# A change to a kernel

A Trainium2 kernel in raw Bass. Each change is traced through the code before it is run; then its result is given, and at the end why.

## The inputs

From the reference program:

~~~python
D_MODEL = 1024
BATCH = 1
SEQ = 256
DEPTH = 1
MLA_HEADS = 8
MLA_Q_RANK = 384
MLA_KV_RANK = 256
MLA_NOPE = 64
MLA_ROPE = 32
MLA_V = 64
MLA_SCALE = 1.0 / math.sqrt(MLA_NOPE + MLA_ROPE)
ROPE_THETA = 10000.0
FOX_HEADS = 8
FOX_DIM = 64
FOX_SCALE = 1.0 / math.sqrt(FOX_DIM)
D_FF = 2816
CONV_WIDTH = 3
BLOCK_Q = 128
EPS = 1e-6
N_ADA = 6
IN_SPLITS = (
    MLA_Q_RANK,
    MLA_KV_RANK,
    MLA_ROPE,
    FOX_HEADS * FOX_DIM,
    FOX_HEADS * FOX_DIM,
    FOX_HEADS * FOX_DIM,
    FOX_HEADS,
    D_MODEL,
    D_MODEL,
)
D_IN = sum(IN_SPLITS)
IN_OFFSETS = tuple(int(v) for v in np.cumsum(IN_SPLITS)[:-1])
D_MIX = D_MODEL
D_CONV = D_MIX // 2
D_ATTN = D_MIX - D_CONV
CONV_GROUPS = 8
HEAD_DIM = 64
V_DIM = 2 * HEAD_DIM
N_HEADS = D_ATTN // V_DIM
Q_WIDTH = N_HEADS * 2 * HEAD_DIM
D_IN_2 = 3 * D_CONV + 2 * Q_WIDTH + N_HEADS * V_DIM
Q_BLOCK = 128
N_EXPERT_GROUPS = 4
EXPERTS_PER_GROUP = 8
TOP_K = 2
D_EXPERT = D_MODEL // 2
_drawn_inputs = setup_inputs
def setup_inputs(seed=0):
    out = dict(first_inputs(seed))
    for name, value in second_inputs(seed + 1).items():
        if name != "x":
            out[name + "_2"] = value
    return out
def setup_inputs(seed=0):
    import zlib
    import numpy as np
    out = dict(_drawn_inputs(seed))
    spreads = {}
    factors = {'q_norm_g': 3.365,
     'kv_norm_g': 2.671,
     'conv_b': 3.641,
     'q_norm_g_2': 2.728,
     'k_norm_g_2': 3.502,
     'lambda_k2_2': 3.998,
     'conv_out_g_2': 11.115,
     'attn_subln_g_2': 12.358,
     'ffn_norm_g_2': 5.17}
    for name, (base, spread) in spreads.items():
        noise = np.random.default_rng([zlib.crc32(name.encode()), seed]).standard_normal(out[name].shape)
        drawn = base * np.exp(spread * noise) if base else spread * noise
        out[name] = __import__('jax').numpy.asarray(drawn.astype(out[name].dtype))
    for name, factor in factors.items():
        out[name] = (out[name] * factor).astype(out[name].dtype)
    return out
~~~

## The kernel

This version passes the check below. Parts that the changes do not touch are left out, as marked.

~~~python
import math
from contextlib import ExitStack
import numpy as np
import concourse.bass as bass
from concourse import mybir
F32 = mybir.dt.float32
F32R = mybir.dt.float32r
I32 = mybir.dt.int32
ALU = mybir.AluOpType
ACT = mybir.ActivationFunctionType
AX_X = mybir.AxisListType.X
P = 128
SEQ = 256
TT = SEQ // P
# ... lines 15 to 41 left out
FIRST_BANKS = (3, 1, 6, 7)
# ... lines 43 to 45 left out
Y_PASS = 4 * PAIRS + 2
# ... lines 47 to 151 left out
def two_pi_parts():
    parts, rest = [], 2 * math.pi
    for _ in range(3):
# ... lines 155 to 159 left out
def build(nc, t, out):
    ctx = ExitStack()
    sems = {}
    def S(name):
        if name not in sems:
            sems[name] = ctx.enter_context(nc.semaphore(name))
        return sems[name]
    def sb(name, shape, dt=F32):
        return ctx.enter_context(nc.sbuf_tensor(name, shape, dt))
    with ctx:
        ps = ctx.enter_context(nc.psum_tensor("ps", [P, 8, 512], F32))
# ... lines 171 to 210 left out
        ident = sb("ident", [P, P])
        tri_ones = sb("tri_ones", [P, 2 * P])
        tri, ones = tri_ones[:, 0:P], tri_ones[:, P:2 * P]
# ... lines 214 to 294 left out
        lsel, oh1, oh2, etmp, l2 = (rt(TT, EPG) for _ in range(5))
        m1, m2, wm, w1, w2 = (rt(TT) for _ in range(5))
# ... lines 297 to 314 left out
        hnH = aH[:, 0:8, :].rearrange("p a b -> p (a b)").rearrange("p (t d) -> p t d", t=TT)
        hnL = aL[:, 0:8, :].rearrange("p a b -> p (a b)").rearrange("p (t d) -> p t d", t=TT)
# ... lines 317 to 324 left out
        items, n_chunk, base_loaded, _ = dense_items()
# ... lines 326 to 360 left out
        def _(sp):
# ... lines 362 to 412 left out
            for i in range(6):
                tt, cs = i % 2, (slice(0, 512), slice(512, 768), slice(768, 1024))[i // 2]
                sp.wait_ge(S("y_sum"), n * Y_PASS + max(i - 1, 0))
# ... lines 416 to 418 left out
        def _(pool):
# ... lines 420 to 427 left out
            link(nc.gpsimd.memset(ident[:], 0.0))
            link(nc.gpsimd.affine_select(out=ident[:], in_=ident[:], compare_op=ALU.not_equal, fill=1.0, base=0,
# ... lines 430 to 473 left out
        def _(act):
# ... lines 475 to 786 left out
            for i in range(4):
# ... lines 788 to 790 left out
                nc.scalar.activation(hnH[:, tt, cs], ps[:, 4 + 2 * tt + hf, :], ACT.Copy).then_inc(S("hn_high"), 1)
                nc.scalar.activation(y_tok[tt][:, cs], ps[:, 4 + 2 * tt + hf, :], ACT.Copy).then_inc(S("y_sum"), 1)
            act.wait_ge(S("y_sum"), 4)
# ... lines 794 to 797 left out
            def gather_out(turn, i, bank):
                act.wait_ge(S("gathered"), turn * 4 + (i + 1))
                for kk in range(2):
                    g2 = ROW["ffn_g2"] + 2 * i + kk
                    ins = nc.scalar.activation(xg[:, 2 * i + kk, :], ps[:, bank, SEQ * kk:SEQ * kk + SEQ], ACT.Copy,
# ... lines 803 to 813 left out
            with act.Fori(0, n) as p:
                for i in range(4):
                    gather_out(p * TURNS, i, FIRST_BANKS[i])
# ... lines 817 to 859 left out
        def _(pe):
            def mm(o_, l, r, start, stop):
                return nc.tensor.matmul(o_, l, r, start=start, stop=stop, skip_group_check=True)
            def chunk(name, ci, xh, xl, by_token, banks=None, first=True, last=True, ready=None, between=None):
# ... lines 864 to 869 left out
                for kk in range(kn):
                    k = k0 + kk
                    if kk and between is not None:
# ... lines 873 to 875 left out
                    st, sp_ = first and k == 0, last and k == it["kn"] - 1
                    h = wh[:, c % CHUNKS, kk * n:(kk + 1) * n]
                    l = wl[:, c % CHUNKS, kk * n:(kk + 1) * n]
                    if by_token:
                        for tt in range(TT):
                            ts = slice(tt * P, tt * P + P)
                            o_ = ps[:, b0 + tt, 0:n]
                            mm(o_, xh[:, k, ts], h, st, False)
                            mm(o_, xl[:, k, ts], h, False, False)
                            ins = mm(o_, xh[:, k, ts], l, False, sp_)
                    else:
                        for m in range(n // P):
                            cs = slice(m * P, m * P + P)
                            o_ = ps[:, b0 + m // 2, 256 * (m % 2):256 * (m % 2) + 256]
                            mm(o_, h[:, cs], xh[:, k, :], st and m % 2 == 0, False)
                            mm(o_, h[:, cs], xl[:, k, :], False, False)
                            ins = mm(o_, l[:, cs], xh[:, k, :], False, sp_)
                ins.then_inc(S("chunk_used"), 1)
            def linear(name, xh, xl, by_token, banks=None, first=True, last=True, ready=None):
                for ci in range(len(IT[name]["chunks"])):
                    chunk(name, ci, xh, xl, by_token, banks, first, last, ready)
            def ada_part(third, i):
# ... lines 898 to 900 left out
                for kk in range(2):
                    k = 2 * i + kk
                    for q in range(4):
                        ins = mm(ps[32 * q:32 * q + 1, 7, :], cact[:, k:k + 1], w[:, kk, 512 * q:512 * q + 512],
                                 k == 0, k == KD - 1)
                ins.then_inc(S("ada_used"), 1)
            def ada_cols(name, c0):
# ... lines 908 to 910 left out
                for kk in range(it["kn"]):
                    k = it["srcs"][0][1] + kk
                    n = it["n"] // 4
                    for q in range(4):
                        ins = mm(ps[32 * q:32 * q + 1, 7, c0:c0 + n], cact[:, k:k + 1], w[:, kk, n * q:n * q + n],
                                 k == 0, k == KD - 1)
                ins.then_inc(S("ada_used"), 1)
            def turn_cols(i, c0, n):
                pe.wait_ge(S("ada_row"), i)
                for c in range(c0, c0 + n, P):
                    ins = nc.tensor.transpose(ps[:, 6, c:c + P], ada_row[:, c:c + P], ident[:])
                ins.then_inc(S("ada_turned"), 1)
            def ada_turn(n):
                pe.wait_ge(S("ada_row"), n)
                for s in range(4):
                    ins = nc.tensor.transpose(ps[:, 6, s * P:s * P + P], ada_row[:, s * P:s * P + P], ident[:])
                ins.then_inc(S("ada_turned"), 1)
            def norm_totals(n, bank, k0=0, k1=KD):
                rows_n = 2 if n == 2 else 1
                for k in range(k0, k1):
                    pe.wait_ge(S("norm_sq"), SQ_BASE[n] + k + 1)
                    for tt in range(TT):
                        ins = mm(ps[:, bank, rows_n * tt:rows_n * tt + rows_n], n_sq[:, k, tt * P:tt * P + P],
                                 gain_sq[:, k, :] if n == 2 else ones[:, 0:1], k == 0 and tt == 0, k == KD - 1)
                if k1 == KD:
                    ins.then_inc(S("norm_sum"), 1)
            def norm_spread(ready, count, src, bank, c0=0):
                pe.wait_ge(S(ready), count)
                for tt in range(TT):
                    ins = mm(ps[:, bank, c0 + tt * P:c0 + tt * P + P], src[:, tt:tt + 1].to_broadcast([P, P]), ident[:],
# ... lines 941 to 944 left out
            for k in range(KD):
                ins = mm(ps[:, 2 + k // 4, P * (k % 4):P * (k % 4) + P], cact[:, k:k + 1].to_broadcast([P, P]), ident[:],
# ... lines 947 to 953 left out
            def keep_warm(n):
                for _ in range(n):
                    mm(ps[:, IT["cq"]["acc"], 0:P], ones, ident[:], True, True)
# ... lines 957 to 977 left out
            for j in range(5):
                for tt in range(TT):
                    src = cqkv[:, tt, j * P:j * P + P]
                    ins = nc.tensor.transpose(ps[:, 4 + j // 2, 256 * (j % 2) + P * tt:256 * (j % 2) + P * tt + P], src, ident[:])
# ... lines 982 to 989 left out
            mm(ps[:, 6, 264:272], ones, logf[:, 0, :], False, False)
# ... lines 991 to 1007 left out
            for i in range(4):
                for src, bank, sem, free in ((q_tok, 4, "q_turned", "qT_out"), (k_tok, 6, "k_turned", "kT_out")):
                    if i >= 2:
                        pe.wait_ge(S(free), i - 1)
                    for hh in range(2):
                        for tt in range(TT):
                            c0 = 256 * hh + P * tt
                            ins = nc.tensor.transpose(ps[0:QK, bank + i % 2, c0:c0 + P], src[:, tt, 2 * i + hh, :], ident[:])
                    ins.then_inc(S(sem), 1)
            def fox_scores(a):
                if a >= 2:
                    pe.wait_ge(S("att_in"), a)
                for tt, (c0, n) in enumerate(((0, P), (P, 2 * P))):
# ... lines 1021 to 1023 left out
                    for i in range(2):
                        r = slice(64 * i, 64 * i + HEADS)
                        ins = mm(ps[:, 2 + i, c0:c0 + n], ident[r, 64 * i + a + i:64 * i + a + i + 1].to_broadcast([HEADS, P]),
# ... lines 1027 to 1038 left out
            def turn(a):
# ... lines 1040 to 1042 left out
                for i, c0 in enumerate((0, P, 2 * P)):
                    ins = nc.tensor.transpose(ps[:, 4, i * P:i * P + P], prob_of(a)[:, c0:c0 + P], ident[:])
# ... lines 1045 to 1096 left out
            for m in range(4):
                o_ = ps[:, it["acc"] + m // 2, 256 * (m % 2):256 * (m % 2) + 256]
                for kk in range(2):
                    h = wh[:, c % CHUNKS, kk * it["n"] + m * P:kk * it["n"] + m * P + P]
                    l = wl[:, c % CHUNKS, kk * it["n"] + m * P:kk * it["n"] + m * P + P]
                    mm(o_, h, hH[:, 6 + kk, :], False, False)
                    mm(o_, h, hL[:, 6 + kk, :], False, False)
                    ins = mm(o_, l, hH[:, 6 + kk, :], False, kk == 1)
# ... lines 1105 to 1127 left out
            for m in range(KD):
                o_ = ps[:, 4 + m // 2, 256 * (m % 2):256 * (m % 2) + 256]
                for kk in range(2):
                    h = wh[:, (it["c0"] + kk) % CHUNKS, m * P:m * P + P]
                    l = wl[:, (it["c0"] + kk) % CHUNKS, m * P:m * P + P]
                    mm(o_, h, aH[:, 8 + kk, :], False, False)
                    mm(o_, h, aL[:, 8 + kk, :], False, False)
                    ins = mm(o_, l, aH[:, 8 + kk, :], False, kk == 1)
# ... lines 1136 to 1155 left out
            def turn_in(src, bank, sem):
                for i in range(2):
                    for hh in range(2):
                        for tt in range(TT):
                            h = 2 * i + hh
                            ins = nc.tensor.transpose(ps[:, bank + i, 256 * hh + P * tt:256 * hh + P * tt + P],
                                                      src[:, tt, h * P:h * P + P], ident[:])
# ... lines 1163 to 1166 left out
            mm(ps[:, 0, 0:2], ones, lam[:, 0:2], True, True).then_inc(S("lam_steps"), 1)
# ... lines 1168 to 1184 left out
            def turn2(h):
# ... lines 1186 to 1188 left out
                for i, c0 in enumerate((0, P, 2 * P)):
                    ins = nc.tensor.transpose(ps[:, 4, i * P:i * P + P], prob_of(N1 + 2 * h)[:, c0:c0 + P], ident[:])
                ins.then_inc(S("diff_turned"), 1)
            def turn_o2(h):
# ... lines 1193 to 1195 left out
                for tt in range(TT):
                    ins = nc.tensor.transpose(ps[:, 5 - h % 2, P * tt:P * tt + P], o2[:, tt, h * P:h * P + P], ident[:])
# ... lines 1198 to 1221 left out
            pe.wait_ge(S("cg_out"), 2)
            chunk("bg", 0, hH, hL, False)
            values2(1)
            scores2(3)
            chunk("bg", 1, hH, hL, False)
            turn2(2)
            turn_o2(0)
            chunk("bg", 2, hH, hL, False)
            values2(2)
            turn2(3)
            chunk("bg", 3, hH, hL, False)
            values2(3)
            turn_o2(1)
            pe.wait_ge(S("att_in"), N1 + N2)
            it = IT["w2o_attn"]
            c = it["c0"]
            pe.wait_ge(S("chunk_low"), c + 1)
            pe.wait_ge(S("mix_low"), 1)
            for m in (4, 5, 6, 7, 0, 1, 2, 3):
                if m == 0:
                    pe.wait_ge(S("cy_ready"), 2)
                cs = slice(m * P, m * P + P)
                o_ = ps[:, m // 2, 256 * (m % 2):256 * (m % 2) + 256]
                mm(o_, wh[:, c % CHUNKS, cs], aH[:, 4, :], m % 2 == 0, False)
                mm(o_, wh[:, c % CHUNKS, cs], aL[:, 4, :], False, False)
                ins = mm(o_, wl[:, c % CHUNKS, cs], aH[:, 4, :], False, False)
            ins.then_inc(S("chunk_used"), 1)
            o_in = ("mix_low", [1, 2, 3, 4])
            turn_o2(2)
            chunk("w2o_attn", 1, aH[:, 4:8], aL[:, 4:8], False, 0, True, False, o_in)
            pe.wait_ge(S("cv_sq"), 1)
            pe.wait_ge(S("o2_out"), 3)
            for tt in range(TT):
                for m in range(4):
                    c0 = 8 * tt + 2 * m
                    ins = mm(ps[:, 6, c0:c0 + 2], csq[:, m, tt * P:tt * P + P], half_ind[:], tt == 0 and m == 0, True)
            ins.then_inc(S("cv_sum"), 1)
            turn_o2(3)
            chunk("w2o_attn", 2, aH[:, 4:8], aL[:, 4:8], False, 0, True, False, o_in)
            pe.wait_ge(S("cv_rstd"), 1)
            for m in range(4):
                for tt in range(TT):
                    for g in range(2):
                        c0 = 8 * tt + 2 * m + g
                        ins = mm(ps[64 * g:64 * g + 64, 6 + m // 2, 256 * (m % 2) + P * tt:256 * (m % 2) + P * tt + P],
                                 rstd[:, c0:c0 + 1].to_broadcast([P, 64]), ident[:], tt == 0 and m % 2 == 0, True)
            ins.then_inc(S("cv_bc"), 1)
            chunk("w2o_attn", 3, aH[:, 4:8], aL[:, 4:8], False, 0, True, False, o_in)
            for ci in range(3):
                chunk("w2o_conv", ci, aH, aL, False, 0, False, True, ("mix_low", [5, 6, 7, 8]))
            def router(k):
                pe.wait_ge(S("xT_ready"), XT_BASE[4] + max(k + 1, 2))
                for tt in range(TT):
                    ins = mm(lg[:, tt, :], xT[:, k, tt * P:tt * P + P], wr[:, k, :], k == 0 and tt == 0, k == KD - 1)
                return ins
            def turn_res(i):
                hf, tt = divmod(i, 2)
                for j in range(4):
                    ins = nc.tensor.transpose(ps[:, 4 + 2 * tt + hf, j * P:j * P + P],
                                              xT[:, 4 * hf + j, tt * P:tt * P + P], ident[:])
                ins.then_inc(S("res_turned"), 1)
            pe.wait_ge(S("router_scaled"), 1)
            pe.wait_ge(S("mixF"), 4)
            it = IT["w2o_conv"]
            c = it["c0"] + 3
            pe.wait_ge(S("chunk_low"), c + 1)
            pe.wait_ge(S("mix_low"), 8)
            for m in range(KD):
                cs = slice(m * P, m * P + P)
                o_ = ps[:, m // 2, 256 * (m % 2):256 * (m % 2) + 256]
                mm(o_, wh[:, c % CHUNKS, cs], aH[:, 3, :], False, False)
                mm(o_, wh[:, c % CHUNKS, cs], aL[:, 3, :], False, False)
                ins = mm(o_, wl[:, c % CHUNKS, cs], aH[:, 3, :], False, True)
                if m % 2:
                    ins.then_inc(S("chunk_used" if m == KD - 1 else "w2o_bank"), 1)
                if m in (3, 5):
                    router(m - 3)
                    router(m - 2)
            for k in range(4, KD):
                ins = router(k)
# ... lines 1302 to 1307 stand in the diff
            mm(ps[:, 2, 32:64], ones_r, s0, False, False)
# ... lines 1309 to 1323 stand in the diff
                    mm(ps[:, 5, 256:259], pick[:, tt, P * r:P * r + P], comb[:, tt, pair, :], tt == 0, tt == TT - 1)
                for tt in range(TT):
                    ins = nc.tensor.transpose(ps[:, 5, P * tt:P * tt + P], pick[:, tt, P * r:P * r + P], ident[:])
                ins.then_inc(S("pick_turned"), 1)
            def gate_or_up(p, part, q):
                for half in range(2):
                    u = PER_PAIR * q + 2 * part + half
                    pe.wait_ge(*unit_loaded(u, p))
                    w = unit(u)
                    for kk in range(4):
                        k = 4 * half + kk
                        if part == 0 and q % 2 == 0 and k % 2 == 0:
                            pe.wait_ge(S("xg_out"), p * (4 * TURNS) + (2 * q + k // 2 + 1))
                        for j in range(2):
                            c0 = 64 * (2 * (q % 2) + j)
                            ins = mm(ps[64 * j:64 * j + 64, part, :], xg[:, k, c0:c0 + 64],
                                     w[:, 2048 * j + 512 * kk:2048 * j + 512 * kk + 512], k == 0, k == KD - 1)
                    ins.then_inc(S("unit_used"), 1)
            def put(tt, c0, n, bank):
                mm(ps[:, bank, 0:n], pickT[:, P * tt:P * tt + P], eH[:, c0:c0 + n], True, False)
                mm(ps[:, bank, 0:n], pickT[:, P * tt:P * tt + P], eL[:, c0:c0 + n], False, True).then_inc(S("e_put"), 1)
            pe.wait_ge(S("npass_ready"), 1)
# ... lines 1346 to 1355 stand in the diff
                    y_sum = p * Y_PASS + 4 * q
                    filled = q % 2 and q < PAIRS - 1
                    gate_or_up(p, 0, q)
                    if q == 0:
                        pe.wait_ge(S("sel"), 2)
                        slots_of(0, 0, 0)
                    gate_or_up(p, 1, q)
                    def put_last(half):
                        for i in (range(0, 2), range(2, 4))[half]:
                            hf, tt = divmod(i, 2)
                            put(tt, 512 * hf, 512, (3, 4, 6, 7)[i])
                    if q:
                        pe.wait_ge(S("e_low"), p * E_PASS + 2 * q)
                        pe.wait_ge(S("pickT_out"), pair)
                        if q >= 2:
                            pe.wait_ge(S("y_sum"), y_sum)
                        put_last(0)
                        if filled:
                            put_last(1)
                    pe.wait_ge(S("e_act"), pair + 1)
                    for f in range(4):
                        ins = nc.tensor.transpose(ps[:, 2, f * P:f * P + P], eact[:, f * P:f * P + P], ident[:])
                    ins.then_inc(S("e_turned"), 1)
                    if q and not filled:
                        put_last(1)
                    if filled:
                        pe.wait_ge(S("pickT_out"), pair + 1)
                        pe.wait_ge(S("pick_half"), turn * 2 + 2)
                        slots_of(parity, 0, q + 1)
                        for i in range(2):
                            pe.wait_ge(S("y_sum"), y_sum + (i + 3))
                            gather(parity, i, 6 + i)
                    for hf in range(2):
                        u = PER_PAIR * q + 4 + hf
                        if hf == 0:
                            pe.wait_ge(S("e_actT"), pair + 1)
                        if q:
                            pe.wait_ge(S("y_sum"), y_sum + (hf + 1))
                        if u == PER_PASS - 1:
                            break
                        pe.wait_ge(*unit_loaded(u, p))
                        w = unit(u)
                        for k in range(4):
                            for j in range(2):
                                ins = mm(ps[64 * j:64 * j + 64, 3 + hf, :], eactT[:, k, 64 * j:64 * j + 64],
                                         w[:, 2048 * j + 512 * k:2048 * j + 512 * k + 512], k == 0, k == 3)
                        ins.then_inc(S("unit_used"), 1)
                        if q % 2 == 0 and hf == 0:
                            pe.wait_ge(S("pickT_out"), pair + 1)
                            slots_of((q // 2) % 2, 1, q + 1)
                        if filled:
                            pe.wait_ge(S("xg_out"), turn * 4 + (hf + 1))
                            gather(parity, 2 + hf, 6 + hf)
                for quarter in range(2):
                    if quarter == 0:
                        pe.wait_ge(*unit_loaded(PER_PASS - 1, p))
                    else:
                        pe.wait_ge(S("quarter_loaded"), p * 16 + 16)
                    w = unit(PER_PASS - 1)[:, 2048 * quarter:2048 * quarter + 2048]
                    for k in range(4):
                        for j in range(2):
                            ins = mm(ps[64 * j:64 * j + 64, 4 - 2 * quarter, 0:256], eactT[:, k, 64 * j:64 * j + 64],
                                     w[:, 1024 * j + 256 * k:1024 * j + 256 * k + 256], k == 0, k == 3)
                    ins.then_inc(S("unit_used" if quarter else "quarter_done"), 1)
                    if quarter == 0:
                        pe.wait_ge(S("e_low"), p * E_PASS + (2 * PAIRS - 1))
                        pe.wait_ge(S("pickT_out"), p * PAIRS + PAIRS)
                        for tt in range(TT):
                            put(tt, 0, 512, tt)
                pe.wait_ge(S("y_sum"), p * Y_PASS + (4 * PAIRS))
                for quarter in range(2):
                    pe.wait_ge(S("e_low"), p * E_PASS + (2 * PAIRS + quarter))
                    for tt in range(TT):
                        put(tt, 512 + 256 * quarter, 256, (6, 7, 3, 5)[2 * quarter + tt])
                pe.wait_ge(S("y_sum"), p * Y_PASS + (Y_PASS + 4))
        @block.vector
        def _(dve):
            chain = [0]
            V = nc.vector
            def link(ins):
# ... lines 1436 to 1450 left out
            def norm_mean(n, count, bank):
                rows_n = 2 if n == 2 else 1
                dve.wait_ge(S("norm_sum"), count)
                cols = ps[:, bank, 0:rows_n * TT].rearrange("p (t r) -> p r t", t=TT)
# ... lines 1455 to 1919 left out
                                ps[:, IT["cg"]["acc"] + i, :].rearrange("p (a b) -> p a b", a=2),
                                cz[:, 2 * i:2 * i + 2, :], ALU.mult).then_inc(S("cg_out"), 1)
            logits_in(N1 + 4)
            logits_in(N1 + 5)
            mean_o2(0)
            split("bg", 2, 3)
            scale_o2(0)
            diffs(2)
            logits_in(N1 + 6)
            logits_in(N1 + 7)
            mean_o2(1)
            split("bg", 3)
            scale_o2(1)
            diffs(3)
            taps(1)
            low_o2(0)
            split("w2o_attn", 0, 1)
            taps(2)
            done("bg")
            for i in range(2):
                v = cy[:, 2 * i:2 * i + 2, :]
                V.tensor_tensor(v, v, ps[:, IT["bg"]["acc"] + i, :].rearrange("p (a b) -> p a b", a=2), ALU.mult)\
                    .then_inc(S("cy_ready"), 1)
            mean_o2(2)
            split("w2o_attn", 1, 2)
            low_o2(1)
            scale_o2(2)
            mean_o2(3)
            split("w2o_attn", 2, 3)
            low_o2(2)
            scale_o2(3)
            dve.wait_ge(S("cv_sum"), 1)
            mean_sq_of(ms, ps[:, 6, :], 8, D_CONV // 8, "cv_ms")
            split("w2o_attn", 3)
            low_o2(3)
            split("w2o_conv", 0, 2)
            dve.wait_ge(S("cv_bc"), 1)
            for m in range(4):
                V.scalar_tensor_tensor(out=cy[:, m, :], in0=cy[:, m, :],
                                       scalar=colT[:, ROW["conv_out_g2"] + m:ROW["conv_out_g2"] + m + 1],
                                       in1=ps[:, 6 + m // 2, 256 * (m % 2):256 * (m % 2) + 256],
                                       op0=ALU.mult, op1=ALU.mult).then_inc(S("mixF"), 1)
            for m in range(4):
                dve.wait_ge(S("mix_high"), N_HEADS2 + m + 1)
                V.tensor_tensor(aL[:, m, :], cy[:, m, :], aH[:, m, :].bitcast(F32), ALU.subtract).then_inc(S("mix_low"), 1)
            split("w2o_conv", 2)
            V.tensor_copy(eL[:, 640:640 + 2 * P], tri_ones[:]).then_inc(S("mixF"), 1)
            for m in range(KD):
                if m == KD - 2:
                    done("w2o_conv")
                elif m % 2 == 0:
                    dve.wait_ge(S("w2o_bank"), m // 2 + 1)
                V.tensor_tensor(xT[:, m, :], ps[:, m // 2, 256 * (m % 2):256 * (m % 2) + 256], xT[:, m, :], ALU.add)\
                    .then_inc(S("xT_ready"), 1)
            def low_tokens(i):
                hf, tt = divmod(i, 2)
                cs = slice(512 * hf, 512 * hf + 512)
                dve.wait_ge(S("hn_high"), i + 1)
                dve.wait_ge(S("y_sum"), i + 1)
                V.tensor_tensor(hnL[:, tt, cs], y_tok[tt][:, cs], hnH[:, tt, cs].bitcast(F32), ALU.subtract)\
                    .then_inc(S("hn_low"), 1)
            gl = lg[:, :, 0:GROUPS]
            def wide(v, n):
                return v.unsqueeze(2).to_broadcast([P, TT, n])
            dve.wait_ge(S("logits"), 1)
            link(V.tensor_reduce(gmax, gl, AX_X, ALU.max))
            link(V.tensor_tensor(gtmp, gl, wide(gmax, GROUPS), ALU.is_equal))
            link(V.tensor_tensor(gtmp, gtmp, desc[:, 0:GROUPS].unsqueeze(1).to_broadcast([P, TT, GROUPS]), ALU.mult))
            link(V.tensor_reduce(wm, gtmp, AX_X, ALU.max))
            link(V.tensor_tensor(goh, gtmp, wide(wm, GROUPS), ALU.is_equal))
            gw = goh.unsqueeze(3).to_broadcast([P, TT, GROUPS, EPG])
            link(V.tensor_tensor(gprod, lg[:, :, GROUPS:LG].rearrange("p t (g e) -> p t g e", g=GROUPS), gw, ALU.mult))
            link(V.tensor_reduce(lsel, gprod.rearrange("p t g e -> p t e g"), AX_X, ALU.add))
            link(V.tensor_tensor(beats, lsel.unsqueeze(2).to_broadcast([P, TT, EPG, EPG]),
                                 lsel.unsqueeze(3).to_broadcast([P, TT, EPG, EPG]), ALU.is_gt))
            link(V.tensor_tensor(beats, beats, later[:].unsqueeze(1).to_broadcast([P, TT, EPG, EPG]), ALU.mult))
            V.tensor_reduce(lost, beats, AX_X, ALU.add)
            link(V.tensor_reduce(kept, beats.rearrange("p t a b -> p t b a"), AX_X, ALU.add))
            link(V.scalar_tensor_tensor(out=lost, in0=lost, scalar=float(EPG - 2), in1=kept, op0=ALU.add, op1=ALU.subtract))
            desc_b = desc[:].unsqueeze(1).to_broadcast([P, TT, EPG])
# ... lines 2000 to 2007 stand in the diff
                                      sel[:, tt].rearrange("p g e -> p (g e)").bitcast(F32), ALU.mult)
            link(ins)
            link(V.tensor_reduce(npass_f[0:1, 0:1], ps[0:1, 2, 64:96], AX_X, ALU.max))
            link(V.tensor_scalar(npass[0:1, 1:2], npass_f[0:1, 0:1], float(CAP - 1), None, ALU.add))
            V.tensor_scalar(npass[0:1, 0:1], npass[0:1, 1:2], int(math.log2(CAP)), None, ALU.arith_shift_right)\
                .then_inc(S("npass_ready"), 1)
            def pick_tokens(e0, parity):
                for tt in range(TT):
                    V.tensor_tensor(pick_in[parity][:, tt, :].rearrange("p (e s) -> p e s", e=PER_IT),
                                    slot_no[:].unsqueeze(1).to_broadcast([P, PER_IT, CAP]),
# ... lines 2018 to 2024 stand in the diff
            V.scalar_tensor_tensor(out=oh1, in0=lost, scalar=2.0, in1=desc_b, op0=ALU.add, op1=ALU.is_equal)
            link(V.scalar_tensor_tensor(out=oh2, in0=lost, scalar=1.0, in1=desc_b, op0=ALU.add, op1=ALU.is_equal))
            V.tensor_reduce(m1, lsel, AX_X, ALU.max)
            link(V.tensor_tensor(l2, oh2, lsel, ALU.mult))
            link(V.tensor_reduce(m2, l2, AX_X, ALU.add))
            V.tensor_tensor(ed, m2, m1, ALU.subtract).then_inc(S("e_shift"), 1)
            dve.wait_ge(S("norm_rstd"), 5)
            for tt in range(TT):
                V.tensor_copy(comb[:, tt, :, 2], rstd[:, tt:tt + 1].to_broadcast([P, PAIRS]))
            dve.wait_ge(S("g_exp"), 1)
            link(V.tensor_reduce(gsum, gexp, AX_X, ALU.add))
            link(V.reciprocal(ggate, gsum))
            link(V.tensor_tensor(ggate, ggate, rstd[:, 0:TT], ALU.mult))
            dve.wait_ge(S("e_exp"), 1)
            link(V.tensor_scalar(w1, ed_e, 1.0, None, ALU.add))
            link(V.reciprocal(w1, w1))
            link(V.tensor_tensor(w2, ed_e, w1, ALU.mult))
            V.tensor_tensor(oh1, oh1, wide(w1, EPG), ALU.mult)
            link(V.tensor_tensor(oh2, oh2, wide(w2, EPG), ALU.mult))
            link(V.tensor_tensor(oh1, oh1, oh2, ALU.add))
            link(V.tensor_tensor(oh1, oh1, wide(ggate, EPG), ALU.mult))
            for tt in range(TT):
                ins = V.tensor_tensor(comb[:, tt].rearrange("p (g a) c -> p g a c", g=GROUPS)[:, :, :, 0:2],
                                      oh1[:, tt].rearrange("p (a c) -> p a c", c=2).unsqueeze(1)
                                      .to_broadcast([P, GROUPS, EPG // 2, 2]),
                                      goh[:, tt].unsqueeze(2).unsqueeze(3).to_broadcast([P, GROUPS, EPG // 2, 2]), ALU.mult)
            ins.then_inc(S("sel"), 1)
            dve.wait_ge(S("y_sum"), 4)
            dve.wait_ge(S("npass_ready"), 1)
            n = dve.value_load(npass[0:1, 0:1], min_val=1, max_val=SEQ // CAP)
            with dve.Fori(0, n) as p:
                def add_put(at, tt, c0, n, bank):
                    v = y_tok[tt][:, c0:c0 + n]
                    dve.wait_ge(S("e_put"), p * Y_PASS + (at + 1))
                    dve.wait_ge(S("y_sum"), p * Y_PASS + (at + 1))
                    V.tensor_tensor(v, v, ps[:, bank, 0:n], ALU.add).then_inc(S("y_sum"), 1)
                def low_out(at, c0, n, bank):
                    dve.wait_ge(S("e_high"), p * E_PASS + (at + 1))
                    cs = slice(c0, c0 + n)
                    V.tensor_tensor(eL[:, cs], ps[:, bank, 0:n], eH[:, cs].bitcast(F32), ALU.subtract).then_inc(S("e_low"), 1)
                for q in range(PAIRS):
                    pair = p * PAIRS + q
                    dve.wait_ge(S("w_out"), pair + 1)
                    dve.wait_ge(S("e_silu"), pair + 1)
                    dve.wait_ge(S("unit_used"), pair * PER_PAIR + 4)
                    V.scalar_tensor_tensor(out=eact, in0=sg, scalar=w_slot[:, 0:1], in1=ps[:, 1, :], op0=ALU.mult, op1=ALU.mult)\
                        .then_inc(S("e_act"), 1)
                    if q:
                        for i in range(4):
                            hf, tt = divmod(i, 2)
                            add_put(4 * q - 4 + i, tt, 512 * hf, 512, (3, 4, 6, 7)[i])
                    if q % 2 == 0 and q < PAIRS - 2:
                        turn = q // 2 + 1
                        dve.wait_ge(S("pick_turned"), pair + 1)
                        pick_tokens(turn * PER_IT, turn % 2)
                    low_out(2 * q, 0, 512, 3)
                    if q < PAIRS - 1:
                        low_out(2 * q + 1, 512, 512, 4)
                low_out(2 * PAIRS - 1, 512, 256, 4)
                for tt in range(TT):
                    add_put(4 * PAIRS - 4 + tt, tt, 0, 512, tt)
                low_out(2 * PAIRS, 768, 256, 2)
                for i in range(4):
                    quarter, tt = divmod(i, 2)
                    add_put(4 * PAIRS - 2 + i, tt, 512 + 256 * quarter, 256, (6, 7, 3, 5)[i])
                V.tensor_scalar(slot_no[:], slot_no[:], float(CAP), None, ALU.add).then_inc(S("slot_next"), 1)
                dve.wait_ge(S("slot_next"), p + 1)
                pick_tokens(0, 0)
def kernel(**inputs):
    import concourse.bacc as bacc
    from concourse.bass_utils import run_bass_kernel_spmd
    nc = bacc.Bacc("TRN2", target_bir_lowering=False, num_devices=1, dynamic_dma_scratch_size=1024)
    given = {k: np.asarray(v) for k, v in inputs.items()}
    def flat(name):
        if name == "w_ada_T":
            return given["w_ada"].reshape(given["w_ada"].shape[-2:]).T
        return given[name].reshape(given[name].shape[-2:])
    def by_row(a, width=P):
        return np.ascontiguousarray(a).reshape(-1, width)
    lam_rows = np.zeros((4, P), np.float32)
# ... lines 2105 to 2114 left out
    items, _, _, total = dense_items()
# ... lines 2116 to 2136 left out
~~~

## The check

Each version is built for the chip and then run in the instruction-level simulator with its race detector on. The run must end, and the outputs must be finite and agree with the reference within bounds. A version can fail by a data race, a semaphore race, a deadlock, NaN or inf, wrong values, a read of memory that it has not written, or a refusal by the build. The simulator fills memory that was never written with NaN and refuses most reads of bytes that still belong to an earlier tile.

## Change 1, to the kernel above

~~~diff
--- before.py
+++ after.py
@@ -1302,6 +1302,10 @@
             ins.then_inc(S("logits"), 1)
             for i in range(4):
                 turn_res(i)
+            def stay_awake(n):
+                for _ in range(n):
+                    mm(ps[:, 3, 0:P], ones, ident[:], True, True)
+            stay_awake(6)
             pe.wait_ge(S("sel"), 1)
             s0, s1 = (sel[:, tt].rearrange("p g e -> p (g e)") for tt in range(TT))
             mm(ps[:, 2, 0:32], tri_r, s0, True, True)
@@ -1309,15 +1313,18 @@
             mm(ps[:, 2, 32:64], tri_r, s1, False, True)
             mm(ps[0:1, 2, 64:96], ones_r[:, 0:1], s0, False, False)
             mm(ps[0:1, 2, 64:96], ones_r[:, 0:1], s1, False, True).then_inc(S("places"), 1)
-            def gather(parity, i, bank):
+            stay_awake(7)
+            def gather_part(parity, i, bank, tokens, first):
                 pick = pick_in[parity]
                 for kk in range(2):
                     k = 2 * i + kk
-                    o_ = ps[:, bank, 256 * kk:256 * kk + 256]
                     for tt in range(TT):
-                        mm(o_, hnH[:, tt, k * P:k * P + P], pick[:, tt, :], kk == 0 and tt == 0, False)
-                        ins = mm(o_, hnL[:, tt, k * P:k * P + P], pick[:, tt, :], False, tt == TT - 1)
-                ins.then_inc(S("gathered"), 1)
+                        ins = mm(ps[:, bank, 256 * kk:256 * kk + 256], tokens[:, tt, k * P:k * P + P], pick[:, tt, :],
+                                 first and kk == 0 and tt == 0, not first and tt == TT - 1)
+                return ins
+            def gather(parity, i, bank):
+                gather_part(parity, i, bank, hnH, True)
+                gather_part(parity, i, bank, hnL, False).then_inc(S("gathered"), 1)
             def slots_of(parity, r, pair):
                 pick = pick_in[parity].bitcast(F32)
                 for tt in range(TT):
@@ -1346,10 +1353,13 @@
             n = pe.value_load(npass[0:1, 0:1], min_val=1, max_val=SEQ // CAP)
             with pe.Fori(0, n) as p:
                 pe.wait_ge(S("pick_half"), p * (2 * TURNS) + 2)
-                for i in range(4):
-                    if i % 2 == 0:
-                        pe.wait_ge(S("hn_low"), i + 2)
-                    gather(0, i, FIRST_BANKS[i])
+                for two in (range(0, 2), range(2, 4)):
+                    pe.wait_ge(S("hn_high"), two[1] + 1)
+                    for i in two:
+                        gather_part(0, i, FIRST_BANKS[i], hnH, True)
+                    pe.wait_ge(S("hn_low"), two[1] + 1)
+                    for i in two:
+                        gather_part(0, i, FIRST_BANKS[i], hnL, False).then_inc(S("gathered"), 1)
                 for q in range(PAIRS):
                     pair = p * PAIRS + q
                     turn, parity = p * TURNS + (q // 2 + 1), (q // 2 + 1) % 2
@@ -2000,8 +2010,7 @@
             link(V.tensor_tensor(etmp, lost, desc_b, ALU.is_lt))
             V.tensor_tensor(sel, etmp.unsqueeze(2).to_broadcast([P, TT, GROUPS, EPG]), gw, ALU.mult).then_inc(S("sel"), 1)
             V.tensor_tensor(gtmp, gl, wide(gmax, GROUPS), ALU.subtract).then_inc(S("g_shift"), 1)
-            for i in range(2):
-                low_tokens(i)
+            low_tokens(0)
             dve.wait_ge(S("places"), 1)
             for tt in range(TT):
                 ins = V.tensor_tensor(posm[:, tt, 0:EXPERTS], ps[:, 2, 32 * tt:32 * tt + 32],
@@ -2018,7 +2027,7 @@
                                     posm[:, tt, e0:e0 + PER_IT].unsqueeze(2).to_broadcast([P, PER_IT, CAP]), ALU.is_equal)\
                         .then_inc(S("pick_half"), 1)
             pick_tokens(0, 0)
-            for i in range(2, 4):
+            for i in range(1, 4):
                 low_tokens(i)
             dve.wait_ge(S("row_sq"), 2)
             mean_sq(ms[:, 0:TT], ssq[:, 0:TT], D, "norm_ms")
~~~

### Trace

1. The diff, hunk by hunk.
 - PE hunk 1: adds `stay_awake(n)`, which writes `ps[:, 3, 0:P]` from `ones` and `ident`. It is called with 6 before the `sel` wait and with 7 after `places`.
 - Same hunk: `gather` is split into `gather_part(parity, i, bank, tokens, first)`, a high part and a low part. `gathered` is incremented on the low part.
 - PE hunk 2: the first gathers of each pass go in pairs (0,1) and (2,3), in banks 3,1 and 6,7. Each pair waits on `hn_high` 2 or 4, issues its high parts, waits on `hn_low` 2 or 4, then issues its low parts.
 - DVE hunk 1: only `low_tokens(0)` remains before the `places` wait.
 - DVE hunk 2: `low_tokens(1..3)` come after `pick_tokens(0, 0)`.

2. `stay_awake(6)`: is bank 3 still being read? The last readers are the residual adds for m = 6 and 7, `ps[:, m // 2, ...]`, each incrementing `xT_ready`. `router(7)` executes `pe.wait_ge(S("xT_ready"), XT_BASE[4] + max(k + 1, 2))`, which is base + 8, so all eight adds have finished. That wait precedes `turn_res` and `stay_awake` on PE. Bank 3 is free.

3. Does `stay_awake` disturb `lg` or `places`? `router(0)` starts right after m = 3 and waits for two adds, the two that empty bank 0. Banks 2 and 3 are still to receive m = 4..7, so `lg` cannot sit in bank 3 while those accumulate. The `places` sums use bank 2. The Trainium skill's PSUM page says a first matmul clears bits over its own 2 KiB bank only, so nothing in bank 0 or 2 is altered. The next writer of bank 3 is gather 0, also on PE, starting with start=True. PE matmuls complete in program order, so no collision or stale partial sum follows.

4. Operands of `stay_awake`: `ones` is `tri_ones[:, P:2 * P]`, F32 SBUF, 128 columns. `ident` is F32 and 128 wide. The output is [128,128] F32 in one bank. `keep_warm` uses the same pair, and `ident` is read by the transposes just before. Both are written long before. Legal.

5. Arithmetic of `gather_part`, i = 0, bank 3. High part: kk=0, tt=0 has start True; kk=0, tt=1 adds; kk=1, tt=0 lands on columns 256..511 with clear bits and overwrites; kk=1, tt=1 adds. The low part has start False everywhere and adds to both halves, with stop at tt=1. Between them only bank 1 is written, so its start flag cannot clear bank 3. The sum is the same four products per half as before. For i = 2,3 the banks are 6 and 7, equally separate. The in-loop `gather` calls run both parts back to back with one `gathered` increment. Values and counts agree.

6. Counts and progress. `two[1] + 1` is 2 for range(0,2) and 4 for range(2,4). `hn_high` gets four increments from ACT, and `hn_low` four from DVE. `low_tokens(1)` now follows `pick_tokens(0, 0)`, but PE needs `pick_half` 2 first and `hn_low` 2 next, and DVE waits on nothing from the gathers in between. `places` needs only `sel` 1, issued before it. No cycle. In later passes both waits are already met.

7. SBUF ordering of the high parts: `hnH` is written by ACT before its `hn_high` increment. Pair (0,1) reads k = 0..3, columns 0..511 of both token tiles, which are i = 0 and 1, so `hn_high` 2 suffices. Pair (2,3) reads columns 512..1023, i = 2 and 3, so 4 suffices. `pick` is covered by `pick_half` 2. The inputs are ordered.

8. Who else reads the destination banks? The old waits were `hn_low` 2 and 4. Each `low_tokens(i)` holds both `dve.wait_ge(S("hn_high"), i + 1)` and `dve.wait_ge(S("y_sum"), i + 1)`, so `hn_low` 4 also carried `y_sum` 4. `turn_res(i)` fills bank `4 + 2 * tt + hf`: i = 0 gives 4, i = 1 gives 6, i = 2 gives 5, i = 3 gives 7. ACT then reads each bank twice: `activation(hnH[:, tt, cs], ps[:, 4 + 2 * tt + hf, :]...)` with `hn_high`, then `activation(y_tok[tt][:, cs], ps[:, 4 + 2 * tt + hf, :]...)` with `y_sum`.

9. Banks 3 and 1 for the first pair: the residual adds are behind `xT_ready` + 8. Neither is a turned-residual bank. Bank 6 for i = 2: its second ACT read is the i = 1 `y_tok` copy, giving `y_sum` 2. PE has passed `hn_low` 2, from `low_tokens(1)`, which waited on `y_sum` 2. Ordered.

10. Bank 7 for i = 3: its second ACT read is the i = 3 `y_tok` copy, `y_sum` 4. PE holds `hn_high` 4, incremented by the instruction before that copy, plus `hn_low` 2. Is there another path from `y_sum` 4 to PE? `npass_ready` and `pick_half` come from DVE after `low_tokens(0)` and `places`, whose chain needs at most `y_sum` 1 there. DVE's `dve.wait_ge(S("y_sum"), 4)` comes much later. PE's own end-of-pass `y_sum` wait is later as well, and `hn_low` 4 now stands after the high matmuls. No path exists in printed lines.

11. So `gather_part(0, 3, 7, hnH, True)` writes `ps[:, 7, 0:512]` while ACT may still read `ps[:, 7, :]` into `y_tok[1][:, 512:1024]`. These are the same bytes and the same bank and quadrants. The four high matmuls into bank 6 only add time; they are not a wait. The Trainium skill's PSUM page describes a TensorE write beside a ScalarE read in one bank and quadrant as a collision.

12. The later passes: bank 7 is guarded by the end-of-pass wait `p * Y_PASS + (Y_PASS + 4)`. Only the first pass is exposed.

13. Weighing: the bank 3 warm-up, the split sums and the semaphore progress close. The unordered ACT read and PE write of bank 7 is independent of data and present in every build of the first pass. Wrong residual values would be a consequence only if the write overlapped the read or landed before it. The forecast is a data race on PSUM bank 7.

Verdict before the run: it fails with a data race (chance of passing: 5 in 100).

### Result

The version failed with a data race.

~~~text
PsumBankConflict: PSUM bank conflict (core 0): PE WRITE(ps) and the earlier Activation READ(ps) both use PSUM bank 7, partitions 0-31, and nothing orders them: the earlier instruction is Activation instruction #449 and engine PE is only synchronized with Activation instructions through #448.
Prior Instruction I-1721 : ACT Activation out=[dt.float32@y_tok1_set+512:[[1024, 128], [1, 512]]] in=[dt.float32@ps_set+3584:[[4096, 128], [1, 512]], 0, 1, 0] func=ActivationFunctionType.Copy  update:S[y_sum]++1
Current Instruction I-6717 :  PE Matmult out=[dt.float32@ps_set+3584:[[4096, 128], [1, 256]]] in=[dt.float32r@pick0_set:[[512, 128], [1, 256]], dt.float32r@aH_set+768:[[3072, 128], [1, 128]]] start_tensor_calc=True stop_tensor_calc=False tile_size=(128, 128) tile_position=(0, 0) 
~~~

## Trying a fix

Step 10 found this, and step 11 names the write. I-1721, Activation #449, is the i = 3 `y_tok` copy from bank 7. `hn_high` 4 reaches only #448, so PE's I-6717 is unordered. The second pair's high parts need `y_sum` 4, formerly carried by `hn_low` 4.

~~~diff
--- before.py
+++ after.py
@@ -1356,4 +1356,6 @@
                 for two in (range(0, 2), range(2, 4)):
                     pe.wait_ge(S("hn_high"), two[1] + 1)
+                    if two[0]:
+                        pe.wait_ge(S("y_sum"), 4)
                     for i in two:
                         gather_part(0, i, FIRST_BANKS[i], hnH, True)
~~~

Count 4 is reached only after the i = 3 copy, so banks 6 and 7 are both read out before the second pair starts. The four copies need nothing from these gathers, so no cycle forms. DVE's later `y_sum` increments follow its own wait for 4 and so come after the counted ones. In later passes the wait is already met. The first pair keeps its early start. The remaining risk is a second fault hidden in left-out lines. Chance of passing: 92 in 100.

The patched version passed the check.

The run confirms that a wait for `y_sum` 4 before the second pair clears the reported conflict; the patched version was not run on a chip. The patch cures the fault. It gives up any overlap of the second pair's high parts with the last `y_tok` copy. Bank 6 needed only `y_sum` 2, so its high part now also waits for the i = 3 copy, which it does not need. That the copies need nothing from the gathers rests partly on left-out lines 788 to 790.

## Why change 1 failed

ACT's last read of the turned residual in bank 7 must be ordered before PE writes the same quadrants of that bank. The message reports that nothing orders the two, and the Trainium skill's PSUM page gives the harm: a TensorE write meeting a ScalarE read in one bank and quadrant raises `PSUM_COLLISION` and mostly corrupts the read. Before the change, `hn_low` 4 stood ahead of the second pair. A chip would be harmed whenever the write overlaps the read or lands before it, since both use the same bytes; how often that would happen was not measured.

The trace in hindsight. The forecast was right, by the real cause. Steps 8, 10 and 11 decide the case, and they hold. Step 3 places `lg` outside bank 3 by inference, and step 4 takes the writing of `ones` and `ident` as early, their full fill and order being partly left out. The patched version keeps the `stay_awake` calls and the split sums, so the simulator accepts both, which settles the doubts of steps 2 to 5 for the checker only. The trace named no second fault, and the run of the patched version showed none.

To carry over. When a wait is moved later or swapped for an earlier signal so that part of the work can start sooner, list every semaphore its producer had itself waited on, and check that every conflicting access by another engine is still ordered before the work that now starts sooner. A second read of the destination PSUM bank, after the signalled one, is one such access.
